# A change to a kernel

A Trainium2 kernel in raw Bass for eight cores. Each change is traced through the code before it is run; then its result is given, and at the end why.

## The inputs

From the reference program:

~~~python
D_MODEL = 1024
BATCH = 8
SEQ = 2048
DEPTH = 2
CTX_LEN = 256
GRID_W = 64
NORM_EPS = 1e-6
N_HEADS = 8
N_KV_HEADS = 2
HEAD_DIM = 64
Q_GROUP = N_HEADS // N_KV_HEADS
Q_WIDTH = N_HEADS * HEAD_DIM
KV_WIDTH = N_KV_HEADS * HEAD_DIM
ROPE_THETA = 10000.0
AXIS_PAIRS = HEAD_DIM // 4
Q_BLOCK = 128
SC_WIDTH = 256
FOURIER_GROUPS = 4
FOURIER_WIDTH = 256
FOURIER_GROUP = FOURIER_WIDTH // FOURIER_GROUPS
POOL_WINDOWS = (2, 4, 8, 16)
POOL_WIDTH = 256
POOL_GROUP = POOL_WIDTH // len(POOL_WINDOWS)
N_BRANCHES = 4
D_FF = 2816
OFF_Q = 0
OFF_K = OFF_Q + Q_WIDTH
OFF_V = OFF_K + KV_WIDTH
OFF_SC = OFF_V + KV_WIDTH
OFF_F = OFF_SC + 3 * SC_WIDTH
OFF_P = OFF_F + FOURIER_WIDTH
OFF_G = OFF_P + POOL_WIDTH
IN_WIDTH = OFF_G + N_BRANCHES * D_MODEL
def setup_inputs(seed: int = 0) -> dict:
    key = jax.random.key(seed)
    ks = jax.random.split(key, 24)
    f32 = jnp.float32
    def nrm(k, shape, scale):
        return jax.random.normal(k, shape, f32) * scale
    L, D = DEPTH, D_MODEL
    return {
        "x": nrm(ks[0], (BATCH, SEQ, D), 1.0),
        "c": nrm(ks[1], (BATCH, D), 1.0),
        "ctx": nrm(ks[2], (BATCH, CTX_LEN, D), 1.0),
        "c_ctx": nrm(ks[3], (D,), 1.0),
        "w_mod": nrm(ks[4], (L, D, 6 * D), 0.5 * D ** -0.5),
        "b_mod": nrm(ks[5], (L, 6 * D), 0.02),
        "norm1": 1.0 + nrm(ks[6], (L, D), 0.02),
        "norm2": 1.0 + nrm(ks[7], (L, D), 0.02),
        "w_in": nrm(ks[8], (L, D, IN_WIDTH), D ** -0.5),
        "conv_sc": nrm(ks[9], (L, 3, SC_WIDTH), 3 ** -0.5),
        "qk_gain": 1.0 + nrm(ks[10], (L, 2, HEAD_DIM), 0.02),
        "pool_mat": nrm(ks[11], (L, len(POOL_WINDOWS), POOL_GROUP, POOL_GROUP), POOL_GROUP ** -0.5),
        "pool_scale": 1.0 + nrm(ks[12], (L, POOL_WIDTH), 0.02),
        "w_br_attn": nrm(ks[13], (L, Q_WIDTH, D), Q_WIDTH ** -0.5),
        "w_br_sc": nrm(ks[14], (L, SC_WIDTH, D), SC_WIDTH ** -0.5),
        "w_br_f": nrm(ks[15], (L, FOURIER_WIDTH, D), FOURIER_WIDTH ** -0.5),
        "w_br_p": nrm(ks[16], (L, POOL_WIDTH, D), POOL_WIDTH ** -0.5),
        "w_out": nrm(ks[17], (L, D, D), D ** -0.5),
        "w_up": nrm(ks[18], (L, D, 2 * D_FF), D ** -0.5),
        "w_conv_ffn": nrm(ks[19], (L, 3, 2 * D_FF), 3 ** -0.5),
        "w_down": nrm(ks[20], (L, D_FF, D), D_FF ** -0.5),
        "final_norm": 1.0 + nrm(ks[21], (D,), 0.02),
    }
~~~

## The kernel

This version passes the check below. Parts that the changes do not touch are left out, as marked.

~~~python
import contextlib
import numpy as np
import ml_dtypes
import concourse.bass as bass
import concourse.mybir as mybir
from concourse.bass_utils import run_bass_kernel_spmd
F32 = mybir.dt.float32
BF16 = mybir.dt.bfloat16
AF = mybir.ActivationFunctionType
ALU = mybir.AluOpType
D = 1024
SEQ = 2048
CTX = 256
NT = SEQ + CTX
DEPTH = 2
DFF = 2816
# ... lines 17 to 25 stand in the diff
def _alloc(name, n):
    global _ns
    _off[name] = (_ns, n)
    _ns += n
# ... lines 30 to 40 left out
CB_BONES = 128
# ... lines 42 to 71 left out
def _consts():
# ... lines 73 to 77 left out
        half = (p // 16) % 2
# ... lines 79 to 89 left out
    for wi, w in enumerate((2, 4, 8, 16)):
        left, right = (w - 1) // 2, w // 2
# ... lines 92 to 114 left out
    def dft(N, wj):
        nn = np.arange(N, dtype=np.int64)
        prod = (np.outer(nn, nn) % N).astype(np.float64) * (2 * np.pi / N)
        sc = 1.0 / np.sqrt(64.0 * N)
# ... lines 119 to 126 left out
def _prep_shared(inp):
# ... lines 128 to 142 left out
    wup = []
    for l in range(DEPTH):
        w = f(inp["w_up"][l])
        a = w[:, :DFF].reshape(D, NFF, 128)
        b = w[:, DFF:].reshape(D, NFF, 128)
# ... lines 148 to 159 stand in the diff
    sh["rope"] = rope
    sh["dftl"] = dftl
    sh["dftc"] = dftc
    sh["identf"] = np.eye(128, dtype=np.float32)
# ... lines 164 to 178 left out
    put("qkg", np.tile(qk.transpose(2, 0, 1), (2, 1, 1)))
# ... lines 180 to 189 left out
TILE_W = [256, 512, 512, 512, 512]
# ... lines 191 to 193 left out
def tiles_of(l):
    return [0, 1, 2, 3, 4] if l < DEPTH - 1 else [1, 2, 3, 4]
def tile_at(i):
    return 0 if i < 2 else 1 + (i - 2) // 4
def subtiles(t):
    return range(0, 2) if t == 0 else range(2 + 4 * (t - 1), 6 + 4 * (t - 1))
# ... lines 200 to 212 left out
def braid(main, fill):
    out, done = [], 0
    for n, step in enumerate(main):
        out.append(step)
        upto = -(-len(fill) * (n + 1) // len(main))
        out += fill[done:upto]
        done = upto
# ... lines 220 to 240 stand in the diff
    for blk in range(8):
        if blk == 4:
# ... lines 243 to 258 stand in the diff
            if ci % 3 == 2:
                yield ("sc_conv", l, ci // 3)
        for t in full:
            for i in subtiles(t)[::2]:
                yield ("xp", l, i)
        for seg in ([0], [1, 2, 3, 4]) if 0 in full else ([1, 2, 3, 4],):
            for ch in range(2):
                for t in seg:
                    for i in subtiles(t)[::2]:
                        yield ("band", l, ch, i)
# ... lines 269 to 282 stand in the diff
        yield ("scores", l, 1)
        nth = 0
        for pi, (ci, t, j, kt, first, last) in enumerate(pairs):
            nth = 0 if first else nth + 1
# ... lines 287 to 292 left out
            if left and nth in (6, 10, 14):
                yield ("mod",) + left.pop(0) + (O_BANKS[(ci + 1) % 2][0],)
            if last:
                yield ("attend", l, ci)
# ... lines 297 to 342 stand in the diff
                    yield ("up", l, j, t, half)
            if behind:
# ... lines 345 to 351 stand in the diff
        pieces, done = [(t, d) for t in full for d in range(8)], 0
    yield ("conv", l) + behind
    yield ("conv", l, None, None)
class Line:
    def __init__(self, sem, step):
        self.sem = sem
        self.step = step
        self.count = 0
class Book:
    def __init__(self):
        self.events = {}
    def tick(self, line, *event):
        line.count += line.step
        self.events[event] = (line, line.count)
        return line.sem, line.step
    def at(self, *event):
        line, count = self.events.get(event, (None, 0))
        return (line.sem if line else None), count
class Ring:
    def __init__(self, n, in_turn=None):
        self.n = n
        self.in_turn = in_turn or n
        self.taken = 0
        self.freed = [()] * n
        self.slots = {}
    def reset(self):
        self.taken = 0
        self.freed = [()] * self.n
    def claim(self, key, *freed_by, slot=None):
        if slot is None:
            slot = self.taken % self.in_turn
            self.taken += 1
        before = self.freed[slot]
        self.freed[slot] = freed_by
        self.slots[key] = slot
        return slot, before
    def slot(self, key):
        return self.slots.get(key, 0)
# ... lines 390 to 393 left out
    def wait_ge(self, sem, count):
        if self.e is None or sem is None or count <= self.seen.get(sem.name, 0):
            return
        self.seen[sem.name] = count
        self.e.wait_ge(sem, count)
class Dry:
    def then_inc(self, sem, step):
        return self
    def matmul(self, *a, **k):
        return self
    def transpose(self, *a, **k):
        return self
    def activation(self, *a, **k):
        return self
    def tensor_tensor(self, *a, **k):
        return self
    def tensor_scalar(self, *a, **k):
        return self
# ... lines 412 to 419 left out
    def dma_start(self, *a, **k):
        return self
def build_nc():
    nc = bass.Bass("TRN2", target_bir_lowering=False, dynamic_dma_scratch_size=8192)
    def din(name, shape, dt=F32):
        return nc.dram_tensor(name, list(shape), dt, kind="ExternalInput").ap()
# ... lines 426 to 432 left out
    dftl_d = din("dftl", [4, 16, 128, 2, 512], BF16)
    dftc_d = din("dftc", [2, 128, 2, 256], BF16)
    wmod_d = din("wmod", [DEPTH, 24, 128, 8, 256])
    win_d = din("win", [DEPTH, 24, 128, 8, 256])
# ... lines 437 to 443 stand in the diff
        def sb(name, shape, dt):
            return es.enter_context(nc.sbuf_tensor(name, list(shape), dt))
        latT = sb("latT", [128, 8, SEQ], F32)
        cxT = sb("cxT", [128, 8, CTX], F32)
        hT = sb("hT", [128, 8, NT], BF16)
        big = sb("big", [128, 8, NT], BF16)
        pbuf = sb("pbuf", [128, 2, NT], BF16)
        area = sb("area", [128, 5760 + 4096 + 256], BF16)
        kv = area[:, 0:5760]
        KT = kv[:, 0:NT]
        Vt = kv[:, NT:5760].rearrange("p (t c) -> p t c", t=18)
# ... lines 455 to 460 stand in the diff
        smalls = sb("smalls_sb", [128, NS], F32)
        modT = sb("modT", [128, DEPTH, 48, 2], F32)
        vecs = sb("vecs", [128, 2, 2, 8], F32)
        scb = sb("scb", [128, 8, 2], BF16)
        wring = sb("ring", [128, 6, 2048], BF16)
# ... lines 466 to 468 left out
        tb = sb("tb", [128, 2, 512], BF16)
        mreg = scratch[:, 0:3072].rearrange("p (s c) -> p s c", s=3)
        ytp = scratch[:, 3072:4096].rearrange("p (s c) -> p s c", s=2)
        epsc = sb("epsc", [128, 1], F32)
        ps = es.enter_context(nc.psum_tensor("ps", [128, 8, 512], F32))
        banks = [ps[:, i, :] for i in range(8)]
        def semaphore(name):
            return es.enter_context(nc.semaphore(name))
        const_in = [Line(semaphore(f"const_in{i}"), 16) for i in range(4)]
# ... lines 478 to 483 stand in the diff
        psum_full = Line(semaphore("psum_full"), 1)
        act_wrote = Line(semaphore("act_wrote"), 1)
# ... lines 486 to 499 stand in the diff
        probs = Ring(3)
# ... lines 501 to 507 stand in the diff
        xcs = bigf[:, 0:4 * NT].rearrange("p (t k s c) -> p t k s c", t=18, k=2, s=2)
        xp = bigf[:, 0:2 * NT].rearrange("p (t c) -> p t c", t=18)
        ones = cbt[:, CB_ONES:CB_ONES + 128]
        bones = cbt[:, CB_BONES:CB_BONES + 128]
# ... lines 512 to 517 left out
            return slice(TILE_C0[t], TILE_C0[t] + TILE_W[t])
        def x_stage(g):
            return stage[:, (g % 2) * 4096:(g % 2) * 4096 + 4096].rearrange("p (t d) -> p t d", t=4)
        def out_stage(t):
# ... lines 522 to 528 stand in the diff
        def prob(key):
            return mreg[:, probs.slot(key), :].rearrange("p (h n) -> p h n", h=2)
        def down_w(l, g, n):
            if g == NGRP - 1:
                return wring[:, weights.slot(("wdn", l, g, n // 2)), (n % 2) * 1024:(n % 2) * 1024 + 1024]
# ... lines 534 to 551 stand in the diff
            return big[:, kk, :] if kk < 8 else pbuf[:, kk - 8, :]
        def column(name, i):
            o = _off[name][0] + i
            return smalls[:, o:o + 1]
# ... lines 556 to 559 left out
        def tensor_program(e, w):
            def x_in_(g):
# ... lines 562 to 564 left out
                for k in range(8):
# ... lines 566 to 571 left out
                    ins.then_inc(*tick(psum_full, "x_tr", g, k))
            def mod(l, blk, at_bank):
# ... lines 574 to 585 left out
            def sq(l, which, t, p):
# ... lines 587 to 593 left out
                for k in (2 * p, 2 * p + 1):
                    w.wait_ge(*at("sq", l, which, t, k))
                    s = squares.slot(("sq", l, which, t, k))
                    e.matmul(banks[bank.slot(key)][:, 0:TILE_W[t]], ones, tb[:, s, 0:TILE_W[t]], start=k == 0,
                             stop=k == 7).then_inc(*tick(psum_full, "sq_mm", l, which, t, k))
# ... lines 599 to 603 left out
            def head(l, which, j, t):
                hn = (l, which, j, t)
                W = TILE_W[t]
                key, half = (("win", l, 0), 0) if which == "k" else (("win", l, 6 + j // 2), j % 2)
                w.wait_ge(*at(*key))
                w.wait_ge(*at(*h_written(l, 0, t)))
                b, before = bank.claim(("head", hn), ("head_sq", hn), ("head_y", hn))
                for ev in before:
                    w.wait_ge(*at(*ev))
                project(b, key, half, t).then_inc(*tick(psum_full, "head_mm", hn))
            def turn(l, which, j, t):
                hn = (l, which, j, t)
                W = TILE_W[t]
                w.wait_ge(*at("head_sq", hn))
# ... lines 618 to 624 stand in the diff
                    b, before = bank.claim(("head_rot", hn), ("head_sin", hn))
                    for ev in before:
                        w.wait_ge(*at(*ev))
                    e.matmul(banks[b][:, 0:W], rot, ytp[:, ys.slot(hn), 0:W], start=True,
                             stop=True).then_inc(*tick(psum_full, "head_rot", hn))
            def v(l, t):
# ... lines 631 to 640 left out
                ins.then_inc(*tick(psum_full, "v_mm", l, t))
            def f(l, half, t):
# ... lines 643 to 647 left out
                project(b, key, half, t).then_inc(*tick(psum_full, "f_mm", l, half, t))
# ... lines 649 to 657 left out
            def dft(l, t):
# ... lines 659 to 675 left out
            def sc(l, ci, t):
# ... lines 677 to 682 left out
            def xp_(l, i):
# ... lines 684 to 695 left out
            def band(l, ch, i0):
# ... lines 697 to 722 left out
            def scores(l, pi):
                ci, t, j, kt, first, last = att_pairs(l)[pi]
# ... lines 725 to 733 left out
            def values(l, pi):
                ci, t, j, kt, first, last = att_pairs(l)[pi]
# ... lines 736 to 749 left out
            def gate(l, c, t, i):
# ... lines 751 to 776 left out
            def out(l, h, t, d):
                W = TILE_W[t]
                cs = Y_GROUPS[h]
# ... lines 780 to 788 left out
            def up(l, j, t, half):
# ... lines 790 to 796 left out
            def down(l, g, t, d):
                W = TILE_W[t]
                js = GROUPS[g]
                for n in range(0, len(js), 2):
                    w.wait_ge(*at("wdn", l, g, n // 2 if g == NGRP - 1 else 0))
                w.wait_ge(*at("act_out", l, js[-1], t))
                b, before = bank.claim(("down", l, g, t, d), ("down_add", l, g, t, d))
                for ev in before:
                    w.wait_ge(*at(*ev))
                for n, j in enumerate(js):
                    ins = e.matmul(banks[b][:, 0:W], down_w(l, g, n)[:, d * 128:d * 128 + 128],
                                   act_chunk(j)[:, cols(t)], start=n == 0, stop=j == js[-1])
                ins.then_inc(*tick(psum_full, "down_mm", l, g, t, d))
            def fin(t, k):
# ... lines 811 to 819 left out
            do = dict(x_in=x_in_, mod=mod, sq=sq, head=head, turn=turn, v=v, f=f, xcs=xcs_, dft=dft, sc=sc, xp=xp_,
                      band=band, pm=pm, scores=scores, values=values, gate=gate, out=out, up=up, down=down, fin=fin)
# ... lines 822 to 824 left out
        def scalar_program(e, w):
            def x_in_(g):
                for k in range(8):
                    w.wait_ge(*at("x_tr", g, k))
                    e.activation(out=resid(g, k), in_=banks[bank.slot(("x", g, k))][:, 0:TILE_W[g]],
                                 func=AF.Identity).then_inc(*tick(act_wrote, "x_out", g, k))
            def cond():
                o = _off["cc"][0]
                w.wait_ge(*at("smalls"))
                e.activation(out=scb[:, :, :].rearrange("p k s -> p (k s)"), in_=smalls[:, o:o + 16],
                             func=AF.Silu).then_inc(*tick(act_wrote, "cond"))
            def sq(l, which, t, p):
                W = TILE_W[t]
                for k in (2 * p, 2 * p + 1):
# ... lines 839 to 842 left out
                    else:
                        w.wait_ge(*at("down_add", l - 1 if which == 0 else l, NGRP - 1, t, k))
# ... lines 845 to 848 left out
                    e.activation(out=tb[:, s, 0:W], in_=resid(t, k), func=AF.Square).then_inc(*tick(act_wrote, *key))
            def norm(l, which, t):
# ... lines 851 to 853 left out
                e.activation(out=r, in_=r, func=AF.Ln,
                             bias=epsc[:, 0:1]).then_inc(*tick(act_wrote, "rstd_ln", l, which, t))
                w.wait_ge(*at("rstd_ln", l, which, t))
                e.activation(out=r, in_=r, func=AF.Exp, scale=-0.5).then_inc(*tick(act_wrote, "rstd", l, which, t))
# ... lines 858 to 874 stand in the diff
                if l:
                    w.wait_ge(*at("act_out", l - 1, NFF - 1, 4))
                s, before = rstds.claim(("head", hn), ("head_out", hn))
                for ev in before:
                    w.wait_ge(*at(*ev))
                w.wait_ge(*at("head_ss", hn))
                e.activation(out=rs[:, s, 0:W], in_=banks[bank.slot(("head_ss", hn))][:, 0:W], func=AF.Ln,
                             bias=epsc[:, 0:1]).then_inc(*tick(act_wrote, "head_ln", hn))
                w.wait_ge(*at("head_ln", hn))
                e.activation(out=rs[:, s, 0:W], in_=rs[:, s, 0:W], func=AF.Exp,
                             scale=-0.5).then_inc(*tick(act_wrote, "head_rstd", hn))
            def v(l, t):
                nt = len(subtiles(t))
                i = subtiles(t)[0]
                w.wait_ge(*at("v_mm", l, t))
                if l:
                    w.wait_ge(*at("down_mm", l - 1, NGRP - 2, 4, 7))
                vt = Vt[:, i:i + nt, :].rearrange("p t (s c) -> p t s c", s=3)
                src = banks[bank.slot(("v", l, t))][:, 0:nt * 128].rearrange("p (t s c) -> p t s c", t=nt, s=2)
                e.activation(out=vt[:, :, 0:3:2, :], in_=src,
                             func=AF.Identity).then_inc(*tick(act_wrote, "v_out", l, t))
            def f(l, half, t):
                w.wait_ge(*at("f_mm", l, half, t))
                if l:
                    w.wait_ge(*at("act_out", l - 1, NFF - 1, 4))
                e.activation(out=pbuf[:, half, cols(t)], in_=banks[bank.slot(("f", l, half, t))][:, 0:TILE_W[t]],
                             func=AF.Identity).then_inc(*tick(act_wrote, "f_out", l, half, t))
# ... lines 902 to 906 left out
            def dft(l, t):
# ... lines 908 to 911 left out
            def sc(l, ci, t):
# ... lines 913 to 917 left out
            def xp_(l, i):
# ... lines 919 to 922 left out
            def band(l, ch, i0):
# ... lines 924 to 928 left out
            def pm(l, ch, t):
                w.wait_ge(*at("pm_mm", l, ch, t))
                e.activation(out=pbuf[:, ch, cols(t)], in_=banks[bank.slot(("pm", l, ch, t))][:, 0:TILE_W[t]],
                             func=AF.Identity,
                             scale=column("pscale", l * 2 + ch)).then_inc(*tick(act_wrote, "pm_out", l, ch, t))
            def values(l, pi):
                ci, t, j, kt, first, last = att_pairs(l)[pi]
# ... lines 936 to 942 left out
                e.activation(out=prob((l, pi))[:, :, 0:W], in_=ps[:, b:b + 2, 0:W], func=AF.Exp,
                             scale=0.125).then_inc(*tick(act_wrote, "exp", l, pi))
            def gate(l, c, t, i):
# ... lines 946 to 953 left out
            def up(l, j, t, half):
# ... lines 955 to 963 left out
            def conv(l, j, t):
                if j is not None:
# ... lines 966 to 971 left out
                    for half in range(2):
                        w.wait_ge(*at("up_out", l, j, t, half))
                        e.activation(out=conv_tile((l, j, t), half), in_=pbuf[:, half, cols(t)], func=AF.Identity,
                                     scale=column("wcf", (l * 44 + 22 * half + j) * 3 + 1)
# ... lines 976 to 983 left out
            def fin(t, k):
# ... lines 985 to 990 left out
            do = dict(x_in=x_in_, cond=cond, sq=sq, norm=norm, head=head, turn=turn, v=v, f=f, xcs=xcs_, dft=dft, sc=sc, xp=xp_,
                      band=band, pm=pm, values=values, gate=gate, up=up, conv=conv, fin=fin)
# ... lines 993 to 995 left out
        def vector_program(e, w):
            e.memset(epsc[:, :], EPS).then_inc(*tick(dve_wrote, "eps"))
            def mod(l, blk, at_bank):
# ... lines 999 to 1002 left out
                e.tensor_scalar(modT[:, l, blk * 2 + 1, :], b[:, 2:4], column("bmod", l * 48 + blk * 2 + 1), None,
                                ALU.add).then_inc(*tick(dve_wrote, "mod_out", l, blk))
            def vecs_(l, half):
# ... lines 1006 to 1013 left out
                ins.then_inc(*tick(dve_wrote, "vecs", l, half))
            def norm(l, which, t):
# ... lines 1016 to 1019 left out
                w.wait_ge(*at("vecs", l, which))
                if which:
                    w.wait_ge(*at("gate_mm", l, 7, t, 3))
                elif l:
                    w.wait_ge(*at("up_mm", l - 1, NFF - 1, t, 1))
                    w.wait_ge(*at("act_out", l - 1, NFF - 1, 4))
                w.wait_ge(*at("rstd", l, which, t))
                r = banks[bank.slot(("norm", l, which, t))][:, 0:W]
                for k in range(8):
                    n, before = temps.claim(("norm", l, which, t, k), ("h_out", l, which, t, k))
                    for ev in before:
                        w.wait_ge(*at(*ev))
                    e.scalar_tensor_tensor(tf[:, n, 0:W], resid(t, k), vecs[:, s, which, k:k + 1], r, ALU.mult,
                                           ALU.mult).then_inc(*tick(dve_wrote, "h_t", l, which, t, k))
                    if k % 2 == 0:
# ... lines 1035 to 1051 stand in the diff
                y = ytp[:, ys.slot(hn), 0:W]
                w.wait_ge(*at("head_y", hn))
                n, before = temps.claim(("head", hn), ("head_out", hn))
                for ev in before:
                    w.wait_ge(*at(*ev))
                t1 = tf[:, n, 0:W]
                if t:
                    rope = table(("rope", hn))
                    w.wait_ge(*at("rope", hn))
                    e.tensor_tensor(t1, y, rope[:, 0, 0:W], ALU.mult).then_inc(*tick(dve_wrote, "head_cos", hn))
# ... lines 1062 to 1064 left out
                    w.wait_ge(*at("head_rot", hn))
                    b = banks[bank.slot(("head_rot", hn))]
                    e.tensor_tensor(tf[:, m, 0:W], b[:, 0:W], rope[:, 1, 0:W],
                                    ALU.mult).then_inc(*tick(dve_wrote, "head_sin", hn))
                    w.wait_ge(*at("head_sum", hn))
                else:
                    e.tensor_copy(t1, y).then_inc(*tick(dve_wrote, "head_copy", hn))
                    w.wait_ge(*at("head_copy", hn))
# ... lines 1073 to 1075 left out
                e.tensor_tensor(head_dst(l, which, j, t), t1, rs[:, rstds.slot(("head", hn)), 0:W],
                                ALU.mult).then_inc(*tick(dve_wrote, "head_out", hn))
            def sc_conv(l, j):
                lo = segments(l)[0][0]
                w.wait_ge(*at("sc_out", l, 3 * j + 2, 4))
                e.tensor_tensor(big[:, 3, lo:NT], big[:, 1, lo:NT], big[:, 2, lo:NT],
                                ALU.mult).then_inc(*tick(dve_wrote, "sc_prod", l, j))
# ... lines 1083 to 1098 left out
            def band(l, ch, i0):
# ... lines 1100 to 1103 left out
            def attend(l, ci):
# ... lines 1105 to 1121 left out
            def gate(l, c, t, i):
# ... lines 1123 to 1137 left out
            def out(l, h, t, d):
# ... lines 1139 to 1144 left out
                e.scalar_tensor_tensor(r, banks[bank.slot(("out", l, h, t, d))][:, 0:W],
                                       mod_column(l, 2, d, int(t == 0)), r, ALU.mult,
                                       ALU.add).then_inc(*tick(dve_wrote, "out_add", l, h, t, d))
            act_left = []
            def conv(l, j, t):
                if j is not None:
                    W, c0 = TILE_W[t], TILE_C0[t]
                    left = int(t > 1)
                    right = int(0 < t < 4)
                    for half in range(2):
# ... lines 1155 to 1158 left out
                        e.scalar_tensor_tensor(c[:, 1 - left:W], u[:, c0 - left:c0 + W - 1] if left else u[:, c0:c0 + W - 1],
                                               column("wcf", o), c[:, 1 - left:W], ALU.mult,
                                               ALU.add).then_inc(*tick(dve_wrote, "conv_1", l, j, t, half))
# ... lines 1162 to 1165 left out
                        e.scalar_tensor_tensor(c[:, 0:W - 1 + right], u[:, c0 + 1:c0 + W + right],
                                               column("wcf", o + 2), c[:, 0:W - 1 + right], ALU.mult,
                                               ALU.add).then_inc(*tick(dve_wrote, what, l, j, t))
                if act_left:
                    key = act_left.pop()
# ... lines 1171 to 1177 stand in the diff
                if j is not None:
                    act_left.append((l, j, t))
            def down(l, g, t, d):
                W = TILE_W[t]
                w.wait_ge(*at("down_mm", l, g, t, d))
                w.wait_ge(*at("down_add", l, g - 1, t, d) if g else at("out_add", l, 2, t, d))
                r = resid(t, d)
                e.scalar_tensor_tensor(r, banks[bank.slot(("down", l, g, t, d))][:, 0:W],
                                       mod_column(l, 5, d, int(t == 0)), r, ALU.mult,
                                       ALU.add).then_inc(*tick(dve_wrote, "down_add", l, g, t, d))
            def fin(t, k):
                w.wait_ge(*at("rstd", DEPTH - 1, 2, t))
                w.wait_ge(*at("act_out", DEPTH - 1, NFF - 1, 4))
                n, before = temps.claim(("fin", t, k), ("fin_tr", t, k))
                for ev in before:
                    w.wait_ge(*at(*ev))
# ... lines 1194 to 1200 stand in the diff
                    do[kind](*args)
        def pool_program(e, w):
            def load(key, dst_of, src):
                s, before = weights.claim(key, *load_freed[key[0]](*key[1:]))
                for ev in before:
                    w.wait_ge(*at(*ev))
                e.dma_start(out=dst_of(wring[:, s, :]), in_=src).then_inc(*tick(weights_in[s], *key))
# ... lines 1208 to 1214 stand in the diff
                                    (("gate_mm", l, (blk - 8) // 2, 4, 2 * (blk % 2) + 1),)),
                wbr=lambda l, c: (("branch_mm", l, c, 4, 3),),
                wup=lambda l, j: (("up_mm", l, j, 4, 1),),
                wdn=lambda l, g, n: (("down_mm", l, g, 4, 7),),
            )
            def full_block(dst):
                return dst
            def mod(l, blk, at_bank):
                load(("wmod", l, blk), full_block, wmod_d[l, blk].rearrange("p k c -> p (k c)"))
            def win(l, blk):
                load(("win", l, blk), full_block, win_d[l, blk].rearrange("p k c -> p (k c)"))
            def norm(l, which, t):
                for k in (1, 3, 5, 7) if which < 2 else ():
                    w.wait_ge(*at("h_t", l, which, t, k))
                    part = tf[:, temps.slot(("norm", l, which, t, k)), 0:TILE_W[t]]
                    e.tensor_scalar(hT[:, k, cols(t)], part, mod_column(l, which * 3, k, int(t == 0)), None,
                                    ALU.add).then_inc(*tick(pool_wrote, "h_out", l, which, t, k))
            def head(l, which, j, t):
# ... lines 1233 to 1241 stand in the diff
                    e.memset(Vt[:, :, 64:128], 1.0).then_inc(*tick(pool_wrote, "v_ones", l))
                    e.dma_start(out=bdpm[:, :, :].rearrange("p a b -> p (a b)"),
                                in_=bdpm_d[:, l * 256:l * 256 + 256]).then_inc(*tick(const_in[3], "bdpm", l))
                if which == "q" and j == 0 and t == tiles_of(l)[0]:
                    win(l, 6)
                    win(l, 7)
            def turn(l, which, j, t):
                hn = (l, which, j, t)
                W = TILE_W[t]
                if t:
                    w.wait_ge(*at("head_sin", hn))
                    t1 = tf[:, temps.slot(("head", hn)), 0:W]
                    e.tensor_tensor(t1, t1, tf[:, temps.slot(("head_sin", hn)), 0:W],
                                    ALU.add).then_inc(*tick(pool_wrote, "head_sum", hn))
            def sc(l, ci, t):
                if ci % 2 == 0 and t == tiles_of(l)[0]:
                    win(l, 2 + ci // 2)
# ... lines 1259 to 1264 stand in the diff
                load(("wbr", l, c), lambda dst: dst[:, 0:1280], wbr_d[l, c].rearrange("p k c -> p (k c)"))
            def fetch_out(l, h):
                if h:
# ... lines 1268 to 1279 stand in the diff
                key = (l, c, t, i)
                if i:
                    acc = rs[:, accs.slot((l, c, t)), 0:W]
                    part = tf[:, temps.slot(("gate", key)), 0:W]
                    w.wait_ge(*at("gated", *key))
                    if i < 3:
                        if i == 2:
                            w.wait_ge(*at("y_add", l, c, t, 1))
                        e.tensor_tensor(acc, acc, part, ALU.add).then_inc(*tick(pool_wrote, "y_add", *key))
                    else:
# ... lines 1290 to 1292 left out
                        e.tensor_tensor(ysum[:, c % 3, cols(t)], acc, part,
                                        ALU.add).then_inc(*tick(pool_wrote, "yt", l, c, t))
            def up(l, j, t, half):
                if t != tiles_of(l)[0] or half:
                    return
                if j + 3 < NFF:
                    wup(l, j + 3)
                g = GROUP_OF[j]
                if j == GROUPS[g][-1] and g < NGRP - 1:
                    if g > 1:
# ... lines 1303 to 1317 stand in the diff
            for kind, *args in order():
                if kind in do:
                    do[kind](*args)
        def sync_program(e, w):
            e.dma_start(out=cbt[:, :], in_=cb_d[:, :]).then_inc(*tick(const_in[0], "cb"))
            e.dma_start(out=smalls[:, :], in_=smalls_d[:, :]).then_inc(*tick(const_in[1], "smalls"))
            e.dma_start(out=identf[:, :], in_=identf_d[:, :]).then_inc(*tick(const_in[2], "identf"))
            def x_in_(g):
# ... lines 1326 to 1329 left out
                e.dma_start(out=x_stage(g)[:, 0:n, :],
                            in_=src.rearrange("(t p) d -> p t d", p=128)).then_inc(*tick(x_in[g % 2], "x", g))
            def claim_table(key, freed_by):
                s, before = tables.claim(key, freed_by)
                for ev in before:
                    w.wait_ge(*at(*ev))
                return table_in[s]
            def turn(l, which, j, t):
# ... lines 1338 to 1344 stand in the diff
                lo, hi = seg_range(t)
                for i in range(lo, hi):
                    key = ("dft", l, t, i)
                    line = claim_table(key, ("dft_mm", l, t, i))
# ... lines 1349 to 1352 left out
            def fin(t, k):
# ... lines 1354 to 1357 left out
            do = dict(x_in=x_in_, turn=turn, dft=dft, fin=fin)
# ... lines 1359 to 1387 left out
def kernel(**inputs):
    sh = _prep_shared(inputs)
    xs = np.asarray(inputs["x"], dtype=np.float32)
    cs = np.asarray(inputs["ctx"], dtype=np.float32)
# ... lines 1392 to 1402 left out
~~~

## The check

Each version is built for the chip and then run in the instruction-level simulator with its race detector on. The run must end, and the outputs must be finite and agree with the reference within bounds. A version can fail by a data race, a semaphore race, a deadlock, NaN or inf, wrong values, a read of memory that it has not written, or a refusal by the build. The simulator fills memory that was never written with NaN and refuses most reads of bytes that still belong to an earlier tile. The race detector takes semaphore waits and drains, with what follows from them, as order. Queue order serves between TensorE's matmuls and transposes, except in the row-tile case below; on another engine it does not order a compute instruction's write after an earlier compute instruction's read, whatever the distance. It also counts as data races, when nothing orders them, two engines on one PSUM bank and 32-partition quadrant, reads included; two matmuls from different row tiles of one tiling mode into one bank and quadrant; and two Pool instructions in which different Q7 cores both read or both write the same 16 partitions, the cores being counted from each operand's start partition. A wait on an engine's compute instruction covers its earlier compute instructions. Most reads of SBUF or PSUM bytes last written under another tensor's name are refused, padding included.

## Change 1, to the kernel above

~~~diff
--- before.py
+++ after.py
@@ -17,9 +17,9 @@
 NFF = 22
 EPS = 1e-6
 GSZ = 4
-NGRP = 6
+NGRP = 5
 Y_GROUPS = [range(0, 3), range(3, 6), range(6, 8)]
-GROUPS = [range(0, 3), range(3, 6), range(6, 10), range(10, 14), range(14, 18), range(18, 22)]
+GROUPS = [range(0, 3), range(3, 6), range(6, 10), range(10, 14), range(14, 22)]
 GROUP_OF = [g for g, js in enumerate(GROUPS) for _ in js]
 _off = {}
 _ns = 0
@@ -148,12 +148,13 @@
         ab = np.concatenate([a, b], axis=2).reshape(D, NFF * 256)
         wup.append(_blk(ab, 256))
     sh["wup"] = np.stack(wup)
-    wdn = np.zeros((DEPTH, NGRP, 128, GSZ, 1024), np.float32)
+    wdn = np.zeros((DEPTH, NGRP + 1, 128, GSZ, 1024), np.float32)
     for l in range(DEPTH):
         w = f(inp["w_down"][l]).reshape(NFF, 128, 1024)
         for j in range(NFF):
             g = GROUP_OF[j]
-            wdn[l, g, :, j - GROUPS[g][0], :] = w[j]
+            n = j - GROUPS[g][0]
+            wdn[l, g + n // GSZ, :, n % GSZ, :] = w[j]
     sh["wdn"] = wdn
     cb, rope, dftl, dftc = _consts()
     sh["cb"] = cb
@@ -220,21 +221,25 @@
     return out if main else fill
 def squares_of(l, which, t):
     return [("sq", l, which, t, p) for p in range(4)]
-def norm_between(l, which, tiles, ahead, after):
-    for n in range(len(tiles) + 2):
+def norm_between(l, which, tiles, lag, ahead, after):
+    for n in range(len(tiles) + lag):
         main = ahead(tiles[n]) if n < len(tiles) else []
-        if n > 1:
-            main = main + after(tiles[n - 2])
+        if n >= lag:
+            main = main + after(tiles[n - lag])
         fill = squares_of(l, which, tiles[n - 1]) if 0 < n <= len(tiles) else []
         for step in braid(main, fill):
             yield step
         if fill:
             yield ("norm", l, which, tiles[n - 1])
 def entry(l, t):
-    steps = [("head", l, "k", 0, t), ("v", l, t), ("turn", l, "k", 0, t)]
-    if t in tiles_of(l):
-        steps += [("f", l, half, t) for half in range(2)]
-    return steps
+    return [("v", l, t)] + ([("f", l, half, t) for half in range(2)] if t in tiles_of(l) else [])
+def heads(l, which, names):
+    steps = []
+    for n, name in enumerate(names):
+        steps.append(("head", l, which) + name)
+        if n:
+            steps.append(("turn", l, which) + names[n - 1])
+    return steps + [("turn", l, which) + names[-1]]
 def order():
     yield ("x_in", 0)
     yield ("cond",)
@@ -243,16 +248,16 @@
             yield ("x_in", 1)
         yield ("mod", 0, blk, None)
     yield ("vecs", 0, 0)
-    for step in norm_between(0, 0, range(5), lambda t: [("x_in", t)] if t > 1 else [], lambda t: entry(0, t)):
+    yield ("fetch_in", 0, 0)
+    yield ("fetch_in", 0, 1)
+    for step in norm_between(0, 0, range(5), 3, lambda t: [("x_in", t)] if t > 1 else [], lambda t: entry(0, t)):
         yield step
     for l in range(DEPTH):
         full = tiles_of(l)
-        for seg in ([0], [1, 2, 3, 4]) if 0 in full else ([1, 2, 3, 4],):
-            for t in seg:
-                for i in subtiles(t):
-                    yield ("xcs", l, i)
-            for t in seg:
-                yield ("dft", l, t)
+        for step in braid([("xcs", l, i) for t in full for i in subtiles(t)], heads(l, "k", [(0, t) for t in range(5)])):
+            yield step
+        for t in full:
+            yield ("dft", l, t)
         for ci in range(6):
             for t in full:
                 yield ("sc", l, ci, t)
@@ -269,14 +274,8 @@
             for ch in range(2):
                 for t in seg:
                     yield ("pm", l, ch, t)
-        behind = None
-        for j in range(4):
-            for t in full:
-                yield ("head", l, "q", j, t)
-                if behind:
-                    yield ("turn", l, "q") + behind
-                behind = (j, t)
-        yield ("turn", l, "q") + behind
+        for step in heads(l, "q", [(j, t) for j in range(4) for t in full]):
+            yield step
         pairs = att_pairs(l)
         left = [(0, blk) for blk in range(8, 24)] + [(1, blk) for blk in range(24)] if l == 0 else []
         yield ("scores", l, 0)
@@ -297,46 +296,54 @@
         yield ("vecs", l, 1)
         if l + 1 < DEPTH:
             yield ("vecs", l + 1, 0)
-        outs = []
-        for h, cs in enumerate(Y_GROUPS):
-            for c in cs:
-                for n, t in enumerate(full):
-                    if c == 7:
-                        break
-                    for step in braid([("gate", l, c, t, i) for i in range(4)], outs):
-                        yield step
-                    if n == 0 and 0 < c < 7:
-                        yield ("fetch", l, c + 1)
-                    if n == 1 and c == cs[0]:
-                        yield ("fetch_out", l, h)
-                    outs = [("out", l, h, t, d) for d in range(8)] if c == cs[-1] else []
+        gates = lambda c, t: [("gate", l, c, t, i) for i in range(4)]
+        outs = lambda h, t: [("out", l, h, t, d) for d in range(8)]
+        left = []
+        for c in range(6):
+            for n, t in enumerate(full):
+                for step in braid(gates(c, t), left):
+                    yield step
+                if n == 0 and 0 < c < 6:
+                    yield ("fetch", l, c + 1)
+                if n == 1 and c in (0, 3):
+                    yield ("fetch_out", l, c // 3)
+                left = outs(c // 3, t) if c % 3 == 2 else []
         for n in range(len(full) + 2):
-            main = [("gate", l, 7, full[n], i) for i in range(4)] if n < len(full) else []
-            if 0 < n <= len(full):
-                main = braid(main, [("out", l, 2, full[n - 1], d) for d in range(8)])
-            if n >= len(full):
-                main = main + [("up", l, 0, full[n - len(full)], half) for half in range(2)]
-            for step in braid(main, squares_of(l, 1, full[n - 2]) if n > 1 else []):
+            first = gates(6, full[n]) if n < len(full) else []
+            second = gates(7, full[n - 1]) if 0 < n <= len(full) else []
+            if n == len(full) + 1:
+                first = [("up", l, 0, full[0], half) for half in range(2)]
+                second = [("up", l, 0, full[1], half) for half in range(2)]
+            if n > 1:
+                left = outs(2, full[n - 2])
+            for step in braid(first, left):
                 yield step
+            left = []
             if n == 0:
+                yield ("fetch", l, 7)
+            if n == 2:
+                yield ("fetch_out", l, 2)
+            if n == len(full):
                 yield ("fetch_up", l)
+            for step in braid(second, squares_of(l, 1, full[n - 2]) if n > 1 else []):
+                yield step
             if n > 1:
                 yield ("norm", l, 1, full[n - 2])
         for step in ffn_order(l, full):
             yield step
         downs = lambda t: [("down", l, NGRP - 1, t, d) for d in range(8)] if t in full else []
         if l + 1 < DEPTH:
-            for step in norm_between(l + 1, 0, full, downs, lambda t: entry(l + 1, t)):
+            for step in norm_between(l + 1, 0, full, 2, downs, lambda t: entry(l + 1, t)):
                 yield step
         else:
-            for step in norm_between(l, 2, full, downs, lambda t: [("fin", t, k) for k in range(8)]):
+            for step in norm_between(l, 2, full, 2, downs, lambda t: [("fin", t, k) for k in range(8)]):
                 yield step
 def ffn_order(l, full):
     behind = None
     pieces, done = [], 0
     for g, js in enumerate(GROUPS):
         tiles = [(j, t) for j in js for t in full]
-        begun = 3
+        begun, until = 3, len(full) * min(len(js), GSZ)
         for n, (j, t) in enumerate(tiles):
             if g or n > 1:
                 for half in range(2):
@@ -345,7 +352,7 @@
                 yield ("conv", l) + behind
             behind = (j, t)
             if n >= begun:
-                upto = -(-len(pieces) * (n + 1 - begun) // (len(tiles) - begun))
+                upto = -(-len(pieces) * (n + 1 - begun) // (until - begun))
                 for piece in pieces[done:upto]:
                     yield ("down", l, g - 1) + piece
                 done = max(done, upto)
@@ -437,7 +444,7 @@
     wbr_d = din("wbr", [DEPTH, 8, 128, 10, 128])
     wout_d = din("wout", [DEPTH, 8, 128, 1024])
     wup_d = din("wup", [DEPTH, NFF, 128, 8, 256])
-    wdn_d = din("wdn", [DEPTH, NGRP, 128, GSZ, 1024])
+    wdn_d = din("wdn", [DEPTH, NGRP + 1, 128, GSZ, 1024])
     out_d = nc.dram_tensor("out", [SEQ, D], F32, kind="ExternalOutput").ap()
     es = contextlib.ExitStack()
     with es:
@@ -455,6 +462,7 @@
         scratch = area[:, 5760:9856]
         bdpm = area[:, 9856:10112].rearrange("p (a b) -> p a b", a=2)
         ysum = area[:, 0:3 * NT].rearrange("p (c t) -> p c t", c=3)
+        first_up = area[:, 2 * NT:2 * NT + 2048]
         wout = area[:, 3 * NT:3 * NT + 3072].rearrange("p (c d) -> p c d", c=3)
         cbt = sb("cbt", [128, NCB], BF16)
         identf = sb("identf_sb", [128, 128], F32)
@@ -478,6 +486,7 @@
         x_in = [Line(semaphore(f"x_in{i}"), 16) for i in range(2)]
         weights_in = [Line(semaphore(f"weights_in{i}"), 16) for i in range(6)]
         out_in = [Line(semaphore(f"out_in{i}"), 16) for i in range(3)]
+        up_in = Line(semaphore("up_in"), 16)
         down_in = [Line(semaphore(f"down_in{i}"), 16) for i in range(2)]
         table_in = [Line(semaphore(f"table_in{i}"), 16) for i in range(3)]
         out_done = [Line(semaphore(f"out_done{i}"), 16) for i in range(2)]
@@ -486,14 +495,13 @@
         dve_wrote = Line(semaphore("dve_wrote"), 1)
         pool_wrote = Line(semaphore("pool_wrote"), 1)
         lines = const_in + x_in + weights_in + out_in + down_in + table_in + out_done
-        lines += [psum_full, act_wrote, dve_wrote, pool_wrote]
+        lines += [up_in, psum_full, act_wrote, dve_wrote, pool_wrote]
         book = Book()
         tick, at = book.tick, book.at
         bank = Ring(8, in_turn=6)
         weights = Ring(6)
         tables = Ring(3)
         squares = Ring(2)
-        key_squares = Ring(2)
         ys = Ring(2)
         rstds = Ring(2)
         temps = Ring(2)
@@ -501,7 +509,7 @@
         gates = squares
         accs = Ring(2)
         conv_ring = Ring(3)
-        rings = [bank, weights, tables, squares, key_squares, ys, rstds, temps, probs, accs, conv_ring]
+        rings = [bank, weights, tables, squares, ys, rstds, temps, probs, accs, conv_ring]
         bigf = big[:, :, :].rearrange("p a b -> p (a b)")
         stage = bigf.bitcast(F32)
         late_stage = hT[:, :, :].rearrange("p a b -> p (a b)").bitcast(F32)
@@ -522,7 +530,10 @@
             s = (t - 1) % 2
             return late_stage[:, s * 4096:s * 4096 + 4096].rearrange("p (t d) -> p t d", t=4)
         def weight_cols(key, half):
-            w = wring[:, weights.slot(key), :].rearrange("p (k c) -> p k c", k=8)
+            if key[0] == "wup" and key[2] == 0:
+                w = first_up[:, :].rearrange("p (k c) -> p k c", k=8)
+            else:
+                w = wring[:, weights.slot(key), :].rearrange("p (k c) -> p k c", k=8)
             return w[:, :, half * 128:half * 128 + 128]
         def table(key):
             return mreg[:, tables.slot(key), :].rearrange("p (a b) -> p a b", a=2)
@@ -534,18 +545,12 @@
             return (kv if g % 2 == 0 else scratch)[:, n * 1024:n * 1024 + 1024]
         def act_chunk(j):
             g = GROUP_OF[j]
-            return big[:, 4 * (g % 2) + j - GROUPS[g][0], :]
+            return big[:, (4 * (g % 2) if g < NGRP - 1 else 0) + j - GROUPS[g][0], :]
         def conv_tile(key, half):
             l, j, t = key
             if j == 0:
                 return big[:, 3 + 4 * half, cols(t)]
             return convs[:, conv_ring.slot(key), half, 0:TILE_W[t]]
-        def head_square(hn):
-            l, which, j, t = hn
-            if which == "q":
-                return tb[:, squares.slot(("head", hn)), 0:TILE_W[t]]
-            o = (0 if l else 16384) + 512 * key_squares.slot(hn)
-            return bigf[:, o:o + TILE_W[t]]
         def head_dst(l, which, j, t):
             return KT[:, cols(t)] if which == "k" else big[:, j, cols(t)]
         def branch_in(kk):
@@ -618,7 +623,7 @@
                 b, before = bank.claim(("head_ss", hn), ("head_ln", hn))
                 for ev in before:
                     w.wait_ge(*at(*ev))
-                e.matmul(banks[b][:, 0:W], bones, head_square(hn), start=True,
+                e.matmul(banks[b][:, 0:W], bones, tb[:, squares.slot(("head", hn)), 0:W], start=True,
                          stop=True).then_inc(*tick(psum_full, "head_ss", hn))
                 if t:
                     w.wait_ge(*at("head_y", hn))
@@ -858,17 +863,20 @@
             def head(l, which, j, t):
                 hn = (l, which, j, t)
                 W = TILE_W[t]
-                if which == "q":
-                    s, before = squares.claim(("head", hn), ("head_ss", hn))
-                else:
-                    s, before = key_squares.claim(hn, ("head_ss", hn))
-                    if l:
-                        w.wait_ge(*at("down_mm", l - 1, NGRP - 2, 4, 7))
+                s, before = squares.claim(("head", hn), ("head_ss", hn))
                 for ev in before:
                     w.wait_ge(*at(*ev))
                 w.wait_ge(*at("head_mm", hn))
-                e.activation(out=head_square(hn), in_=banks[bank.slot(("head", hn))][:, 0:W],
+                e.activation(out=tb[:, s, 0:W], in_=banks[bank.slot(("head", hn))][:, 0:W],
                              func=AF.Square).then_inc(*tick(act_wrote, "head_sq", hn))
+                s, before = ys.claim(hn, ("head_rot", hn) if t else ("head_copy", hn),
+                                     ("head_cos", hn) if t else ("head_copy", hn))
+                for ev in before:
+                    w.wait_ge(*at(*ev))
+                if l:
+                    w.wait_ge(*at("down_mm", l - 1, NGRP - 2, 4, 7))
+                e.activation(out=ytp[:, s, 0:W], in_=banks[bank.slot(("head", hn))][:, 0:W], func=AF.Identity,
+                             scale=column("qkg", l * 2 + (which == "k"))).then_inc(*tick(act_wrote, "head_y", hn))
             def turn(l, which, j, t):
                 hn = (l, which, j, t)
                 W = TILE_W[t]
@@ -1035,17 +1043,6 @@
                         w.wait_ge(*at("h_t", l, which, t, k))
                         e.tensor_scalar(hT[:, k, cols(t)], tf[:, n, 0:W], mod_column(l, which * 3, k, s), None,
                                         ALU.add).then_inc(*tick(dve_wrote, "h_out", l, which, t, k))
-            def head(l, which, j, t):
-                hn = (l, which, j, t)
-                W = TILE_W[t]
-                s, before = ys.claim(hn, ("head_rot", hn) if t else ("head_copy", hn), ("head_cos", hn) if t else ("head_copy", hn))
-                for ev in before:
-                    w.wait_ge(*at(*ev))
-                w.wait_ge(*at("head_sq", hn))
-                b = banks[bank.slot(("head", hn))]
-                y = ytp[:, s, 0:W]
-                e.tensor_scalar(y, b[:, 0:W], column("qkg", l * 2 + (which == "k")), None,
-                                ALU.mult).then_inc(*tick(dve_wrote, "head_y", hn))
             def turn(l, which, j, t):
                 hn = (l, which, j, t)
                 W = TILE_W[t]
@@ -1171,7 +1168,9 @@
                     kl, kj, kt = key
                     w.wait_ge(*at("conv_done", *key))
                     w.wait_ge(*at("silu", *key))
-                    if GROUP_OF[kj] > 1:
+                    if kj >= GROUPS[-1][GSZ]:
+                        w.wait_ge(*at("down_mm", kl, NGRP - 2, 4, 7))
+                    elif GROUP_OF[kj] > 1:
                         w.wait_ge(*at("down_mm", kl, GROUP_OF[kj] - 2, 4, 7))
                     e.tensor_tensor(act_chunk(kj)[:, cols(kt)], conv_tile(key, 0), conv_tile(key, 1),
                                     ALU.mult).then_inc(*tick(dve_wrote, "act_out", *key))
@@ -1194,7 +1193,7 @@
                 e.scalar_tensor_tensor(tf[:, n, :], resid(t, k), column("fnorm", k),
                                        banks[bank.slot(("norm", DEPTH - 1, 2, t))][:, :], ALU.mult,
                                        ALU.mult).then_inc(*tick(dve_wrote, "h_t", DEPTH - 1, 2, t, k))
-            do = dict(mod=mod, vecs=vecs_, norm=norm, head=head, turn=turn, sc_conv=sc_conv, band=band, attend=attend, gate=gate,
+            do = dict(mod=mod, vecs=vecs_, norm=norm, turn=turn, sc_conv=sc_conv, band=band, attend=attend, gate=gate,
                       out=out, conv=conv, down=down, fin=fin)
             for kind, *args in order():
                 if kind in do:
@@ -1208,7 +1207,7 @@
             last = {0: 4, 1: 4}
             load_freed = dict(
                 wmod=lambda l, blk: (("mod_mm", l, blk),),
-                win=lambda l, blk: ((("v_mm", l, 4),) if blk == 0 else (("f_mm", l, 1, 4),) if blk == 1 else
+                win=lambda l, blk: ((("v_mm", l, 4), ("head_mm", (l, "k", 0, 4))) if blk == 0 else (("f_mm", l, 1, 4),) if blk == 1 else
                                     (("sc_mm", l, 2 * (blk - 2) + 1, 4),) if blk < 5 else
                                     (("xp_mm", l, 16),) if blk == 5 else
                                     (("head_mm", (l, "q", 2 * (blk - 6) + 1, 4)),) if blk < 8 else
@@ -1233,9 +1232,6 @@
                 hn = (l, which, j, t)
                 W = TILE_W[t]
                 if which == "k" and t == 0:
-                    if l == 0:
-                        win(l, 0)
-                        win(l, 1)
                     if l:
                         w.wait_ge(*at("pm_mm", l - 1, 1, 4))
                         w.wait_ge(*at("down_mm", l - 1, NGRP - 2, 4, 7))
@@ -1259,6 +1255,8 @@
             def xp_(l, i):
                 if i == subtiles(tiles_of(l)[0])[0]:
                     win(l, 5)
+            def fetch_in(l, blk):
+                win(l, blk)
             def fetch(l, c):
                 win(l, 8 + 2 * c)
                 win(l, 9 + 2 * c)
@@ -1268,12 +1266,15 @@
                     w.wait_ge(*at("out_mm", l, h - 1, 4, 7))
                 else:
                     w.wait_ge(*at("values", l, len(att_pairs(l)) - 1))
+                if h == 2:
+                    e.dma_start(out=first_up, in_=wup_d[l, 0].rearrange("p k c -> p (k c)")
+                                ).then_inc(*tick(up_in, "wup", l, 0))
                 for c in Y_GROUPS[h]:
                     e.dma_start(out=wout[:, c % 3, :], in_=wout_d[l, c]).then_inc(*tick(out_in[c % 3], "wout", l, c))
             def wup(l, j):
                 load(("wup", l, j), full_block, wup_d[l, j].rearrange("p k c -> p (k c)"))
             def fetch_up(l):
-                for j in range(3):
+                for j in (1, 2):
                     wup(l, j)
             def gate(l, c, t, i):
                 W = TILE_W[t]
@@ -1303,15 +1304,18 @@
                         w.wait_ge(*at("down_mm", l, g - 2, 4, 7))
                     else:
                         w.wait_ge(*at("out_mm", l, 2, 4, 7))
+                    if g == 1:
+                        w.wait_ge(*at("up_mm", l, 0, 4, 1))
                     e.dma_start(out=(kv if g % 2 == 0 else scratch)[:, 0:GSZ * 1024],
                                 in_=wdn_d[l, g].rearrange("p j c -> p (j c)")
                                 ).then_inc(*tick(down_in[g % 2], "wdn", l, g, 0))
-                if j == NFF - 3:
-                    for n in range(2):
-                        load(("wdn", l, NGRP - 1, n), full_block,
-                             wdn_d[l, NGRP - 1, :, 2 * n:2 * n + 2, :].rearrange("p j c -> p (j c)"))
-                if j == NFF - 2 and l + 1 < DEPTH:
+                for n in {NFF - 4: (0, 1), NFF - 3: (2,), NFF - 2: (3,)}.get(j, ()):
+                    load(("wdn", l, NGRP - 1, n), full_block,
+                         wdn_d[l, NGRP - 1 + n // 2, :, 2 * (n % 2):2 * (n % 2) + 2, :].rearrange("p j c -> p (j c)"))
+                if j == NFF - 1 and l + 1 < DEPTH:
                     win(l + 1, 0)
+            def down(l, g, t, d):
+                if g == NGRP - 1 and t == tiles_of(l)[0] and d == 0 and l + 1 < DEPTH:
                     win(l + 1, 1)
             do = dict(mod=mod, norm=norm, head=head, turn=turn, sc=sc, xp=xp_, fetch=fetch, fetch_out=fetch_out, gate=gate,
                       fetch_up=fetch_up, up=up)
@@ -1338,7 +1342,7 @@
                 hn = (l, which, j, t)
                 if t:
                     if l and which == "k" and t == 1:
-                        w.wait_ge(*at("down_mm", l - 1, NGRP - 3, 4, 7))
+                        w.wait_ge(*at("down_mm", l - 1, NGRP - 2, 4, 7))
                     line = claim_table(("rope", hn), ("head_sin", hn))
                     e.dma_start(out=table(("rope", hn)), in_=rope_d[t - 1]).then_inc(*tick(line, "rope", hn))
             def dft(l, t):
~~~

### Trace

1. Hunks in order.
- Constants: `NGRP` 6 to 5, last group `range(14, 22)`; host `wdn` becomes [2, 6, 128, 4, 1024].
- `norm_between` gains `lag`; `entry` keeps only v and f; `heads` is new.
- `order()`: new steps `("fetch_in", 0, 0)` and `("fetch_in", 0, 1)`; K heads braided with xcs; dft after; gate/out/up/sq reordered.
- `ffn_order`: `until` bounds the piece spreading.
- Memory: `wdn_d` shape; `first_up` = `area[:, 4608:6656]`; semaphore `up_in`; `key_squares` gone.
- `weight_cols` sends wup 0 to `first_up`; `act_chunk` puts group 4 in big rows 0 to 7; `head_square` replaced by `tb`.
- Scalar: `head` gains the `head_y` write; Vector loses `head`; the `act_out` wait changes.
- Pool: `load_freed` for win 0; `win(0)`, `win(1)` leave `head`; new `fetch_in`; `first_up` DMA; `fetch_up` loads 1 and 2; wdn load points move; `win(l + 1, 1)` moves into a new `down`.
- Sync: rope waits on group `NGRP - 2`.

2. Last group. wdn host rows: j = 14 gives n = 0, row 4, column 0; j = 18 gives n = 4, row 5, column 0; j = 21 gives row 5, column 3. The four pool pieces read rows `NGRP - 1 + n // 2` = 4, 4, 5, 5, two columns each, and `down_w` uses piece `n // 2`. The layouts agree. The host array and `wdn_d` have the same shape.

3. Do the group 4 activations overwrite live rows? j = 14 to 17 go to rows 0 to 3, last read by group 2, and wait on `GROUP_OF[kj] - 2` = 2. j = 18 to 21 go to rows 4 to 7, read by group 3, and wait on `("down_mm", kl, NGRP - 2, 4, 7)`, group 3. Are those downs issued by then? In layer 0 `until` = 5 · 4 = 20, so at n = 19, the end of j = 17, `upto` = ceil(40 · 17 / 17) = 40 and every piece is out. In layer 1, `until` = 16 and the 32 pieces end at n = 15. No wait loop arises here.

4. Pool wdn loads. At j = 18, `wup(21)` comes first and reuses the slot of wup 15. Pieces 0 and 1 reuse wup 16 and 17, then piece 2 at j = 19 reuses 18, piece 3 at j = 20 reuses 19, and `win(1, 0)` at j = 21 reuses 20. Each waits on an up whose weights are already loaded, so Pool does not block itself.

5. `first_up` covers area 4608 to 6656, inside ysum slot 2 (4608 to 6912). Its DMA sits behind `w.wait_ge(*at("out_mm", l, h - 1, 4, 7))` with h = 2, so the outs of c = 3 to 5, slot 2's last readers, are over; c = 6 and 7 use slots 0 and 1. wdn group 0 writes area 0 to 4096, clear of it. wdn group 1 starts at 5760 and is held by the added `w.wait_ge(*at("up_mm", l, 0, 4, 1))`. `up_in` reaches 16 in layer 0 and 32 in layer 1, with one DMA in flight.

6. `head_y` on ScalarE. It reads the head bank after `head_sq` on the same engine, and the bank's next owner waits on both events. ScalarE may read PSUM, and the scale is a [128, 1] operand. The ys ring has two slots; in head 0, head 1, turn 0, head 2, the third claim needs `head_rot` and `head_cos` of head 0, or `head_copy` where head 0 is tile 0, which turn 0 issues earlier. Layer 1 waits for group 3's downs before writing scratch, group 3's weight home. That holds.

7. Who loads the input weights now? `win(l, 0)` and `win(l, 1)` left Pool's `head`. Their layer 0 replacement is the body `def fetch_in(l, blk): win(l, blk)`, reached through the step `("fetch_in", 0, 0)`. The dispatch loop is `if kind in do: do[kind](*args)`. Pool's dictionary is printed as context after the new functions: `do = dict(mod=mod, norm=norm, head=head, turn=turn, sc=sc, xp=xp_, fetch=fetch, fetch_out=fetch_out, gate=gate,` then `fetch_up=fetch_up, up=up)`. It holds neither `fetch_in` nor `down`. The hunk ends at that line, old line 1317, and the printed loop follows it at once, so no later addition fits between.

8. The loop therefore skips both `fetch_in` steps silently. `win(0, 0)` and `win(0, 1)` are never issued. `win(1, 1)`, now only in Pool's `down`, is never issued either. `win(1, 0)` survives in `up`.

9. Does the consumer hang? TensorE's `head` does `w.wait_ge(*at(*key))` with key `("win", 0, 0)`. `Book.at` finds no event and returns `(None, 0)`; `wait_ge` returns when `sem is None`. No wait is emitted, so no deadlock follows.

10. Which bytes are read? `weights.slot(("win", 0, 0))` is `self.slots.get(key, 0)`, slot 0. Layer 0 starts with `("mod", 0, blk, None)` for blk 0 to 7, and Pool's `mod` loads each: slots 0, 1, 2, 3, 4, 5, 0, 1. Slot 0 thus holds w_mod block 6, a full [128, 2048] write to `wring` itself. The read is of written memory under the right name, not NaN.

11. Is it a race instead? The DMA of block 6 was followed by that block's modulation matmuls on TensorE; the body of TensorE's `mod` is left out, but it produces the `mod_mm` that the slot's release names. The next loads, win 2 to 5, take counts 8 to 11, slots 2 to 5. Win 6, count 12, returns to slot 0, and its listed release is only `mod_mm` of block 6. Before it, though, Pool ran the K `turn` steps and waited on `head_sin` up to t = 4. VectorE wrote that after `head_rot`, which TensorE issued after every v, f and K head matmul. A wait on an engine's compute instruction covers its earlier compute instructions, so the overwrite is ordered. No race is certain here.

12. What are the values? K for all five tiles is hT times columns of w_mod block 6 instead of the K columns of w_in. RMS normalisation keeps K finite but unrelated to the reference. V and f have their key lines left out; win 0's release names `v_mm` and win 1's names `f_mm`, so both presumably fall to slot 0 too. The printed K path alone changes all attention scores. In layer 1, any consumer of `("win", 1, 1)` likewise takes slot 0's stale weights.

13. NaN or inf? The stale weights of layer 0 are normal draws scaled 0.5/32 and cast to bf16, and the exp input is bounded by the head normalisation. The numbers should stay finite.

14. Forecast. The earliest fault is the missing dispatch entry: on every schedule the kernel projects K from stale modulation weights, without a wait and without an error. The places in steps 2 to 6 closed on their waits. The run should end with finite outputs far from the reference. A smaller possibility is a race around the unprotected slot 0 in layer 1, or a check in the left-out tail that notices the missing event.

Verdict before the run: it gives wrong values (chance of passing: 3 in 100).

### Result

The version deadlocked.

~~~text
DeadlockException: Deadlock detected!
simulate(): machine quiescent with 5 timeline(s) still parked — deadlock:
  Core 0: PL waits for DVE, DVE waits for PE, PE waits for PL.
  Core 0: PL is stuck at I-30473 (EventSemaphore, just before kernel.py:1289): dve_wrote (Sem125) is 529 and must be >= 532. DVE I-25598 (TensorScalarPtr, kernel.py:1142) would add 1, but comes 2 instructions after I-25596, where DVE is stuck; 2009 more instructions would add to it.
  Core 0: DVE is stuck at I-25596 (EventSemaphore, just before kernel.py:1142): psum_full (Sem123) is 1598 and must be >= 1599. PE I-6662 (Matmult, kernel.py:791) would add 1, but comes 5 instructions after I-6657, where PE is stuck; 2452 more instructions would add to it.
  Core 0: PE is stuck at I-6657 (EventSemaphore, just before kernel.py:791): out_in0 (Sem112) is 32 and must be >= 48. PL I-30483 (DMACopy, kernel.py:1273) would add 16, but comes 10 instructions after I-30473, where PL is stuck; 3 more instructions would add to it.
  Core 0: ACT is stuck at I-19878 (EventSemaphore, just before kernel.py:960): psum_full (Sem123) is 1598 and must be >= 1601. PE I-6662 (Matmult, kernel.py:791) would add 1, but comes 5 instructions after I-6657, where PE is stuck; 2452 more instructions would add to it.
  Core 0: SP is stuck at I-226 (EventSemaphore, just before kernel.py:1347): psum_full (Sem123) is 1598 and must be >= 2072. PE I-6662 (Matmult, kernel.py:791) would add 1, but comes 5 instructions after I-6657, where PE is stuck; 2452 more instructions would add to it.
~~~

## Trying a fix

The cycle is one of issue order. `out_in0` gains 16 for each of `wout` 0, 3 and 6, so PE, at 32 and needing 48, is in layer 0's first `("out", 0, 2, ...)` and lacks `wout` 6. The loop over `n` braids `outs(2, full[0])` into `first` at n = 2, and only then yields `fetch_out` for h = 2. Pool first reaches a `y_add` at line 1289 and waits for DVE's `gated`; DVE waits in `out` at line 1142 for PE's matmul; Pool's DMA at line 1273 comes later. The fetch must precede those outs, yet follow the n = 0 braid that issues `("out_mm", l, 1, 4, 7)`: n = 1 supplies both. Steps 7 and 8 hold as a second fault: Pool's `do` lacks `fetch_in` and `down`, so three `win` loads are missing. Both entries are added.

~~~diff
--- before.py
+++ after.py
@@ -322,5 +322,5 @@
             if n == 0:
                 yield ("fetch", l, 7)
-            if n == 2:
+            if n == 1:
                 yield ("fetch_out", l, 2)
             if n == len(full):
@@ -1319,5 +1319,5 @@
                     win(l + 1, 1)
             do = dict(mod=mod, norm=norm, head=head, turn=turn, sc=sc, xp=xp_, fetch=fetch, fetch_out=fetch_out, gate=gate,
-                      fetch_up=fetch_up, up=up)
+                      fetch_up=fetch_up, up=up, fetch_in=fetch_in, down=down)
             for kind, *args in order():
                 if kind in do:
~~~

At n = 1 Pool waits only for outs that PE issued in the n = 0 braid, and its DMAs precede every use of `wout` 6 and 7 and of `first_up`. The two new entries restore the claims of win 0 and 1; their slots were released by modulation blocks 2 and 3, and `win(1, 1)` follows all ups of chunk 21. Left-out waits on moved steps could still hide a race, but the printed ones close. Chance of passing: 80 in 100.

The patched version passed the check.

The pass confirms that the cycle is gone and that both edits hold together; nothing ran on a chip. The first edit cures the deadlock by placing the load before its reader. The second restores three missing loads, but no run tested either hunk alone, so the wrong values expected without it stay unproven. No wait is added and no part of the change is given up. No other printed load needs moving.

## Why change 1 failed

The rule, from the code: every engine program walks `order()` in sequence, so a load must come earlier on Pool than any step in which Pool needs results blocked behind its reader. Before the change, `if n == 1 and c == cs[0]:` fetched h = 2 after the second tile of c = 6, while its outs began only with c = 7.

A chip would hang too: the waits are in the program, and the Trainium skill's page on debugging hangs lists unsatisfiable semaphore waits as a cause.

The trace in hindsight. No step visited the reordered tail loop; step 1 only noted "gate/out/up/sq reordered". Step 5 checked which bytes the `first_up` DMA in `fetch_out` touches and the wait before it, but did not check that the place of `fetch_out` in `order()` precedes the outs of h = 2. Writing out n = 2 would have shown `for step in braid(first, left)` above `if n == 2:`, and Pool's `w.wait_ge(*at("gated", *key))` ahead of the load.

Step 14 was therefore wrong to say that the run should end, and its verdict of wrong values was wrong with it. The missing dispatch entry does come earlier in `order()` than the tail loop, but it is not the fault that stopped the run. The finding itself, steps 7 to 10, was sound, and the patched version adds both entries. By the code that fault emits no wait and no error, so the run passed over it and stopped at the deadlock. Wrong values from it alone, and step 13's finite outputs, were not shown by any run.

To carry over. When a change reorders a step list shared by several engine programs, write out the iteration where a consumer first appears, and check that its load comes earlier on the loading engine than any wait that depends on work behind that consumer. Do this even after another certain fault has been found.
